# A change to a kernel

A Trainium2 kernel in raw Bass. Each change is traced through the code before it is run; then its result is given, and at the end why.

## The inputs

From the reference program:

~~~python
D_MODEL = 2048
BATCH = 1
SEQ = 256
DEPTH = 1
ATTN_HEADS = 8
HEAD_DIM = 128
ATTN_WIDTH = ATTN_HEADS * HEAD_DIM
CONV_WIDTH = D_MODEL // 2
CONV_K = 3
MOBA_BLOCK = 256
MOBA_TOP_K = 3
QUERY_CHUNK = 64
D_FF = 4 * D_MODEL
PLE_DIM = 256
RMS_EPS = 1e-6
IN_SIZES = (ATTN_WIDTH, ATTN_WIDTH, ATTN_WIDTH, CONV_WIDTH, CONV_WIDTH, CONV_WIDTH, D_MODEL, D_MODEL)
IN_COLS = sum(IN_SIZES)
N_MIXERS = 2
N_META = 16
CONV_WIDTH_2 = 31
HEAD_DIM_2 = 64
N_HEADS = D_MODEL // HEAD_DIM_2
N_KV_HEADS = N_HEADS // 8
GROUP = N_HEADS // N_KV_HEADS
WINDOW = 128
BLOCK = 128
N_BUCKETS = 32
MAX_DISTANCE = 128
D_FF_2 = ((8 * D_MODEL + 3 * 256 - 1) // (3 * 256)) * 256
QKV_WIDTH = (N_HEADS + 2 * N_KV_HEADS) * HEAD_DIM_2
LN_EPS = 1e-5
NEG_INF = -1e30
_drawn_inputs = setup_inputs
def setup_inputs(seed=0):
    out = dict(first_inputs(seed))
    for name, value in second_inputs(seed + 1).items():
        if name != "x":
            out[name + "_2"] = value
    return out
def setup_inputs(seed=0):
    import zlib
    import numpy as np
    out = dict(_drawn_inputs(seed))
    spreads = {}
    factors = {'g_q': 8.0,
     'g_k': 8.0,
     'g_ple': 8.0,
     'conv_b_in_2': 4.461,
     'conv_b_dw_2': 2.784,
     'conv_ln_g_2': 4.317,
     'conv_ln_b_2': 4.998,
     'conv_b_out_2': 3.063,
     'norm_mix_pre_2': 4.579,
     'norm_mix_post_2': 5.173,
     'norm_ffn_pre_2': 4.368,
     'norm_ffn_post_2': 6.367}
    for name, (base, spread) in spreads.items():
        noise = np.random.default_rng([zlib.crc32(name.encode()), seed]).standard_normal(out[name].shape)
        drawn = base * np.exp(spread * noise) if base else spread * noise
        out[name] = jnp.asarray(drawn.astype(out[name].dtype))
    for name, factor in factors.items():
        out[name] = (out[name] * factor).astype(out[name].dtype)
    return out
~~~

## The kernel

This version passes the check below. Parts that the changes do not touch are left out, as marked.

~~~python
from contextlib import ExitStack
import concourse.bass as bass
from concourse import mybir
F32 = mybir.dt.float32
F32R = mybir.dt.float32r
ALU = mybir.AluOpType
ACT = mybir.ActivationFunctionType
AX_X = mybir.AxisListType.X
ds = bass.ds
P = 128
D = 2048
T = 256
KT = D // P
# ... lines 14 to 16 left out
FF1 = 4 * D
PLE = 256
META = 16
TM = T + META
# ... lines 21 to 24 left out
NEG = -1e30
RING = 4
UNIT = 1024
HPW = 256
# ... lines 29 to 35 stand in the diff
CENTRE_TILES = 4
FIRST_CENTRED = 14
OUT_POOL = ((0, 0), (1, 0), (2, 1))
OUT_DVE = ((2, 0), (3, 0), (3, 1), (0, 1), (1, 1))
TURNED = ((0, 0), (1, 0), (2, 0), (3, 0), (2, 1), (3, 1), (0, 1), (1, 1))
XSLOTS = 4
def plan():
# ... lines 43 to 46 left out
    sizes += [("gate", 8, 4), ("conv2", 16, 4), ("out2", 8, 4)]
    for r, pairs in enumerate((8, 8, 6)):
        sizes += [(f"glu{r}", 2 * pairs, 4), (f"back{r}", 8, pairs // 2)]
    at, hp, unit = {}, 0, 0
    for name, n, per in sizes:
        at[name] = (hp, unit)
# ... lines 53 to 55 left out
def two_block_kernel(nc, io, out):
    at, _, UNITS = plan()
    with ExitStack() as ctx:
        def sb(name, shape, dt=F32, where=ctx):
            return where.enter_context(nc.sbuf_tensor(name, shape, dt))
        def sem(name):
            return ctx.enter_context(nc.semaphore(name))
        r = sb("r", [P, KT, T])
        A = sb("A", [P, KT, 2 * TM], F32R)
        B = sb("B", [P, KT, 2 * T], F32R)
# ... lines 66 to 72 left out
        acc = sb("acc", [P, 2 * T])
        var = sb("var", [P, 2 * T])
        root = sb("root", [P, 2 * T])
        rstd = sb("rstd", [P, TM])
# ... lines 77 to 80 left out
        taps2 = sb("taps2", [P, KT, TAPS2])
# ... lines 82 to 84 left out
            S = sb("S", [P, 3 * P], F32, early)
# ... lines 86 to 91 left out
        gp = ctx.enter_context(nc.psum_tensor("gp", [P, 4, 512], F32))
        xp = ctx.enter_context(nc.psum_tensor("xp", [P, 4, 512], F32))
        ones = ones_r[:].bitcast(F32)
# ... lines 95 to 120 left out
        cin2 = area(0, KT, LEN2)
        V = area(KT * LEN2, KT, T)
        U = area(KT * LEN2 + KT * T, KT, T)
        F = area(0, KT, T)
        diag_at = KT * LEN2 + KT * T
        diag_last = area(diag_at, PE_LAST, P)
        centre, minus_centre = var[:, T:2 * T], xp[:, 1, 0:T]
# ... lines 128 to 130 left out
        rt = work[:, KT * T:KT * T + 2 * D].rearrange("p (a d) -> p a d", a=2)
        ot = work[:, KT * T + 2 * D:KT * T + 4 * D].rearrange("p (a d) -> p a d", a=2)
        table_ahead = work[:, 12800:12803]
        post_rstd = xp[:, 1, 0:T]
        first_r = [gp[:, 2, 0:T], gp[:, 3, 0:T]]
# ... lines 136 to 141 left out
        def by_token(bank):
            return xp[:, bank, T:T + 8].rearrange("p (a t) -> p a t", t=2)
        vec = {}
        for row, name in enumerate(["g_mix", "g_mlp", "g_ple"]):
            vec[name] = (0, 16 * row)
        vec["b_in"], vec["b_dw"], vec["ln_g"], vec["ln_b"] = (0, 48), (0, 80), (0, 96), (0, 112)
# ... lines 148 to 153 stand in the diff
            return sum(DVE_END - first_tap(k) for k in range(i))
        def col(name, i):
            half, c = vec[name]
            return gv[:, half, ds(c + i, 1)]
        loaded = [sem(f"loaded{i}") for i in range(RING)]
        hi_ready, lo_ready, unit_used = sem("hi_ready"), sem("lo_ready"), sem("unit_used")
        cross_out, evacuated = sem("cross_out"), sem("evacuated")
        x_loaded = [sem(f"x_loaded{i}") for i in range(4)]
        v_loaded, late_loaded, gain_loaded = sem("v_loaded"), sem("late_loaded"), sem("gain_loaded")
        consts, consts0 = sem("consts"), sem("consts0")
# ... lines 164 to 170 stand in the diff
        r_updated, r_hi, r_ready = sem("r_updated"), sem("r_hi"), sem("r_ready")
        qk_sq, qk_sum, qk_var, qk_ln, qk_root = sem("qk_sq"), sem("qk_sum"), sem("qk_var"), sem("qk_ln"), sem("qk_root")
        qk_newton, qk_rstd, qk_hat, vh_ready = sem("qk_newton"), sem("qk_rstd"), sem("qk_hat"), sem("vh_ready")
        scored, masked, maxed, neg_max, expd = sem("scored"), sem("masked"), sem("maxed"), sem("neg_max"), sem("expd")
# ... lines 175 to 188 left out
        c2_normed, c2_sig, c2_pad = sem("c2_normed"), sem("c2_sig"), sem("c2_pad")
        tap_done, v_ready, last_halves = sem("tap_done"), sem("v_ready"), sem("last_halves")
        diag_ready, diag_last_ready, pe_tapped = sem("diag_ready"), sem("diag_last_ready"), sem("pe_tapped")
        seeded = sem("seeded")
        first_added, centre_sum, centre_ready, bias_ready = (sem("first_added"), sem("centre_sum"), sem("centre_ready"),
                                                             sem("bias_ready"))
# ... lines 195 to 215 left out
        W = {n: tiles(io[n]) for n in ("w_in", "w_attn_out", "w_conv_out", "w_o", "w_up", "w_down", "w_ple_gate",
# ... lines 217 to 220 left out
        def _(sp):
            def load(n, slot, src, first=False):
                if not first:
                    sp.wait_ge(lo_ready, n - RING + 1)
                dst = stage[:, slot, :].rearrange("p (k n) -> p k n", k=src.shape[1])
                sp.dma_start(dst, src).then_inc(loaded[slot], 16)
# ... lines 227 to 244 left out
            win = W["w_in"]
            xv = io["x"].rearrange("b (a p) d -> p (b a) d", p=P)
            for c in range(4):
                sp.dma_start(xt[:, :, 512 * c:512 * c + 512], xv[:, :, 512 * c:512 * c + 512]).then_inc(x_loaded[c], 16)
                load(c, c, win[:, 4 * c:4 * c + 4, 0:HPW], first=True)
# ... lines 250 to 255 left out
            half_panels("attn_out", W["w_attn_out"])
            half_panels("conv_out", W["w_conv_out"])
            sp.wait_ge(cb_mul, 4)
            sp.dma_start(p_raw, io["p"].rearrange("a b (k p) d -> p (a b k) d", p=P)).then_inc(late_loaded, 16)
            sp.wait_ge(vh_ready, HEADS)
            sp.dma_start(meta_raw, io["meta_tokens_2"]).then_inc(late_loaded, 16)
            panels("w_o", W["w_o"], 4, 0)
            with sp.Fori(0, 1) as _it:
                for u in range(4):
                    load(at["ple"][1] + u, u, W["w_ple_proj"][:, 0:2, 512 * u:512 * u + 512])
            with sp.Fori(0, 4) as rnd:
                with sp.Fori(0, 4) as it:
                    for j in range(2):
                        panel(at["up0"][1] + 64 * rnd + 8 * it + 4 * j, 0, W["w_up"], 0, KT,
                              rnd * D + it * (2 * HPW) + j * HPW)
                with sp.Fori(0, 4) as it:
                    for j in range(2):
                        for u in range(4):
# ... lines 274 to 285 stand in the diff
                if n == 8:
                    panels(f"back{rnd}", W["ffn_w_down_2"], 4, 0, row0=rnd * KT)
                else:
                    n0 = at["back2"][1]
                    with sp.Fori(0, 2) as it:
                        for j in range(4):
                            panel(n0 + 12 * it + 3 * j, 3 * j, W["ffn_w_down_2"], 2 * KT, 12, (4 * it + j) * HPW)
            def store(block, signal, n):
                c, t = block
                sp.wait_ge(signal, n)
                sp.dma_start(out.rearrange("b (a p) d -> p (b a) d", p=P)[:, t, 512 * c:512 * c + 512],
# ... lines 297 to 305 left out
            sp.wait_ge(stored, 16 * 8)
        @block.tensor
        def _(pe):
            def step(hp, j, n0, M, kt0=0, units=4, slot0=0, ready=None, after=None, single=False, hi_first=False, mid=None):
                for u in range(units):
                    slot = (slot0 + u) % RING
                    pe.wait_ge(hi_ready if hi_first else lo_ready, n0 + u + 1)
                    if u == 0 and not (isinstance(hp, int) and hp == 0):
                        pe.wait_ge(evacuated, XSLOTS + hp - 1)
                    for k in range(4):
# ... lines 316 to 319 left out
                        elif ready and k % 2 == 0:
                            pe.wait_ge(ready[0], ready[1] + ready[2] * u + ready[2] // 2 * (k // 2 + 1))
                        kt = kt0 + 4 * u + k
                        first, last = u == 0 and k == 0, u == units - 1 and k == 3
                        for m in range(2):
                            c = k * HPW + m * P
                            hi, lo = whi[:, slot, c:c + P], wlo[:, slot, c:c + P]
                            bank = gp[:, 2 * j + m, :]
                            nc.tensor.matmul(bank.rearrange("p (a t) -> p a t", a=2), hi, both_parts(M, kt),
                                             start=first, stop=False)
                            if not hi_first:
                                done = nc.tensor.matmul(bank[:, T:2 * T], lo, M[:, kt, 0:T], start=False, stop=last)
                    if hi_first:
                        pe.wait_ge(lo_ready, n0 + u + 1)
                        for k in range(4):
                            for m in range(2):
                                c = k * HPW + m * P
                                done = nc.tensor.matmul(gp[:, 2 * j + m, T:2 * T], wlo[:, slot, c:c + P], M[:, kt0 + 4 * u + k, 0:T],
                                                        start=False, stop=u == units - 1 and k == 3)
                    done.then_inc(unit_used, 1)
# ... lines 340 to 342 left out
            def body(phase, it, M, ready, hooks=None, kt0=0, single=False, hi_first=False, mid=None):
                hp0, n0 = at[phase]
                for j in range(2):
                    after = {u - 4 * j: f for u, f in (hooks or {}).items() if u // 4 == j}
# ... lines 347 to 355 stand in the diff
                    for i, src in enumerate(srcs):
                        c = column(t)
                        done = nc.tensor.matmul(xp[:, bank, c:c + 1], src[:, t * P:t * P + P], sums_of,
                                                start=(i == 0), stop=(i == len(srcs) - 1))
                return done
            def spread(n, o):
                for t in range(2):
                    pe.wait_ge(diag_made, 2 * n + t + 1)
                    done = nc.tensor.matmul(o[:, t * P:t * P + P], ones, token_diag[:, t * P:t * P + P], start=True, stop=True)
                done.then_inc(rstd_spread, 1)
            def keep_busy(n, bank):
                for _ in range(n):
                    nc.tensor.matmul(bank[:, 0:P], ones, ones, start=True, stop=True)
            pe.wait_ge(consts, 3)
            keep_busy(4, gp[:, 0, :])
            pe.wait_ge(gain_loaded, 16)
            nc.tensor.transpose(xp[:, 1, 0:KT], first_gain, ident[0:KT, 0:KT]).then_inc(vec_turned, 1)
            def turn_x(c):
# ... lines 374 to 376 left out
                if c == 3:
                    pe.wait_ge(h1_ready, 4)
                    pe.wait_ge(evacuated, 1)
                for kk in range(4):
                    for t in range(2):
                        kt = 4 * c + kk
                        done = nc.tensor.transpose(x_home(c)[:, kk, t * P:t * P + P], xt[:, t, kt * P:kt * P + P], ident[:])
                    if kk % 2:
                        done.then_inc(x_turned, 1)
            keep_busy(2, gp[:, 0, :])
# ... lines 387 to 439 left out
            for k in range(KT):
                done = nc.tensor.transpose(xp[:, 3, k * TAPS2:(k + 1) * TAPS2], taps_raw[:, k * P:k * P + P],
                                           ident[0:TAPS2, 0:TAPS2])
            done.then_inc(vec_turned, 1)
# ... lines 444 to 464 left out
            for k in range(KT):
                done = nc.tensor.transpose(xp[:, 2, k * META:(k + 1) * META], meta_raw[:, k * P:k * P + P],
                                           ident[0:META, 0:META])
            done.then_inc(late_turned, 1)
# ... lines 469 to 471 left out
            nc.tensor.matmul(xp[:, 1, 0:META], ones, meta_acc, start=True, stop=True).then_inc(meta_sum, 1)
            pe.wait_ge(p_ready, 1)
            hp0, n0 = at["ple"]
            for u in range(4):
                pe.wait_ge(lo_ready, n0 + u + 1)
                for j in range(2):
                    pair = 2 * u + j
                    if pair < 4:
                        pe.wait_ge(evacuated, XSLOTS + hp0 - 1 + pair // 2)
                    else:
                        pe.wait_ge(ple_out, pair - 3)
                    for m in range(2):
                        o = gp[:, pair % 4, m * T:m * T + T]
                        for k in range(2):
# ... lines 486 to 488 left out
                            done = nc.tensor.matmul(o, wlo[:, u, c:c + P], pT[:, k, 0:T], start=False, stop=(k == 1))
                    done.then_inc([ple_half, unit_used][j], 1)
# ... lines 491 to 502 left out
            def conv2(i, j, after=None):
                hp0, n0 = at["conv2"]
                for u in range(4):
# ... lines 506 to 516 stand in the diff
                        nc.tensor.matmul(o, hi, A[:, kt, TM:2 * TM], start=False, stop=False)
                        done = nc.tensor.matmul(o, lo, A[:, kt, 0:TM], start=False, stop=last)
                    done.then_inc(unit_used, 1)
                    for f in (after or {}).get(u, ()):
                        f()
            def taps(i, half, free=True, seed=True):
                def f():
                    pe.wait_ge(evacuated, XSLOTS + at["conv2"][0] + i + 1)
                    pe.wait_ge(diag_ready, PE_TAPS * i + PE_TAPS)
                    if seed:
                        pe.wait_ge(seeded, i + 1)
                    if free:
                        pe.wait_ge(v_ready, i - 1)
                    for a in range(PE_TAPS):
                        t = DVE_END + a
                        done = nc.tensor.matmul(xp[:, 2 + half, 0:T], diag[:, PE_TAPS * half + a, :],
                                                cin2[:, ds(i, 1), t:t + T].rearrange("p k t -> p (k t)"),
                                                start=(a == 0), stop=(a == PE_TAPS - 1))
                    done.then_inc(pe_tapped, 1)
                return f
            def sum_for_centre():
                pe.wait_ge(first_added, 1)
                pe.wait_ge(var_ready, 4)
                nc.tensor.matmul(xp[:, 0, 0:T], ones, acc[:, 0:T], start=True, stop=False)
                nc.tensor.matmul(xp[:, 0, 0:T], ones, acc[:, T:2 * T], start=False, stop=True).then_inc(centre_sum, 1)
            conv2(0, 0, {3: [lambda: column_sums(3)]})
            for i in range(1, 8):
                conv2(i, i % 2, {2 if i == 1 else 1: [taps(i - 1, (i - 1) % 2, free=i >= 3)],
                                 3: [sum_for_centre] if i == 6 else []})
            with pe.Fori(4, 7) as half:
# ... lines 547 to 551 left out
            pe.wait_ge(evacuated, XSLOTS + at["conv2"][0] + 16)
            pe.wait_ge(diag_last_ready, PE_LAST)
            pe.wait_ge(v_ready, 14)
            for a in range(PE_LAST):
                t = DVE_LAST + a
                done = nc.tensor.matmul(xp[:, 3, 0:T], diag_last[:, a, :], cin2[:, KT - 1, t:t + T],
                                        start=(a == 0), stop=(a == PE_LAST - 1))
            done.then_inc(pe_tapped, 1)
# ... lines 560 to 567 left out
            token_sums(2, lambda t: 4 + 2 * t + 1, [cross[:, 1, :]]).then_inc(stat_ready, 1)
            nc.tensor.matmul(xp[:, 0, 0:T], ones, V[:, KT - 1, :], start=False, stop=True).then_inc(last_sum, 1)
# ... lines 570 to 573 left out
            pe.wait_ge(acc_ready, 45)
# ... lines 575 to 578 left out
            token_sums(0, lambda t: 3 * t + 2, [root[:, T:2 * T]]).then_inc(stat_ready, 1)
# ... lines 580 to 590 left out
            def turn_r(t, o, tiles_of):
                for c in tiles_of:
                    for k in range(4):
                        done = nc.tensor.transpose(o[:, c, k * P:k * P + P], r[:, 4 * c + k, t * P:t * P + P], ident[:])
                done.then_inc(r_turned, 1)
# ... lines 596 to 602 left out
            def last_panel(t):
                a = t * P
                for m in range(2):
                    o = gp[:, 2 + t, m * T:m * T + T].rearrange("p (a t) -> p a t", a=2)
                    for u in range(3):
                        slot = (21 + u) % RING
                        pe.wait_ge(lo_ready, n0 + 21 + u + 1)
                        if t == 0 and m == 0 and u == 0:
                            pe.wait_ge(evacuated, XSLOTS + hp0 + 6)
                            pe.wait_ge(rt_copied, 1)
                        for k in range(4):
                            kt, c = 4 * u + k, k * HPW + m * P
                            done = nc.tensor.matmul(o, whi[:, slot, c:c + P], both_parts(B, kt)[:, :, a:a + P],
                                                    start=kt == 0, stop=kt == 11)
                            if t == 0:
                                done = nc.tensor.matmul(xp[:, 3, m * T:m * T + T], wlo[:, slot, c:c + P], B[:, kt, 0:T],
                                                        start=kt == 0, stop=kt == 11)
                done.then_inc(half_done, 1)
            def half_sums(t):
# ... lines 622 to 628 left out
                for m in range(2):
                    done = nc.tensor.matmul(gp[:, 0, 2 * t + 1:2 * t + 2], root[:, m * T + t * P:m * T + t * P + P], sums_of,
                                            start=(m == 0), stop=(m == 1))
                done.then_inc(stat_ready, 1)
            def turn_f(t, c):
                for k in range(4):
                    done = nc.tensor.transpose(xp[:, c, k * P:k * P + P], F[:, 4 * c + k, t * P:t * P + P], ident[:])
# ... lines 636 to 660 left out
        def _(act):
# ... lines 662 to 670 left out
            def take_cross(hp, j, units_done, waited=None, bias=None):
# ... lines 672 to 675 left out
                else:
                    for m in range(2):
                        last = nc.scalar.activation(cross[:, m, :], gp[:, 2 * j + m, T:2 * T], ACT.Identity, bias=bias(m))
# ... lines 679 to 698 left out
            def diagonal_of_tokens(k):
                act.wait_ge(rstd_ready, k + 1)
                for t in range(2):
                    nc.scalar.activation(token_diag[:, t * P:t * P + P], ident[:], ACT.Copy,
                                         scale=tok[:, 3, t:t + 1]).then_inc(diag_made, 1)
            def apply_gain(src, gain, k, h, done):
# ... lines 705 to 708 left out
                for m in range(2):
                    t = src[:, ds(2 * h + m, 1), :]
                    last = nc.scalar.activation(t, t, ACT.Copy, scale=col(gain, 2 * h + m))
# ... lines 712 to 716 left out
            def hi_of_x(c, half):
                act.wait_ge(x_turned, 2 * c + half + 1)
                for kk in (2 * half, 2 * half + 1):
                    nc.scalar.activation(A[:, 4 * c + kk, 0:T], x_home(c)[:, kk, :], ACT.Copy,
                                         scale=col("g_mix", 4 * c + kk)).then_inc(x_hi, 1)
# ... lines 722 to 826 left out
            nc.scalar.activation(pT[:, :, 0:T], xp[:, 1, :].rearrange("p (k t) -> p k t", k=2), ACT.Copy).then_inc(late_hi, 1)
            nc.scalar.activation(metaT[:].rearrange("p k t -> p (k t)"), xp[:, 2, 0:KT * META], ACT.Copy).then_inc(late_hi, 1)
            def hi_of_r(c0, M, gain, hp, meta=0):
                act.wait_ge(r_updated, c0 + hp + 1)
                for m in range(2):
                    nc.scalar.activation(part(M, 0, 2 * hp + m, 1, meta), r[:, ds(2 * hp + m, 1), :], ACT.Copy,
                                         scale=col(gain, 2 * hp + m)).then_inc(r_hi, 1)
# ... lines 834 to 840 left out
            for u in range(4):
                for j in range(2):
                    pair = 2 * u + j
                    act.wait_ge(*[(ple_half, u + 1), (unit_used, n0 + u + 1)][j])
                    nc.scalar.activation(PP[:, 2 * pair:2 * pair + 2, :], gp[:, pair % 4, :].rearrange("p (m t) -> p m t", m=2),
                                         ACT.Copy).then_inc(ple_out, 1)
# ... lines 847 to 851 left out
            nc.scalar.activation(root[:, T:TM], var[:, T:TM], ACT.Ln).then_inc(meta_act, 1)
            act.wait_ge(meta_act, 1)
            nc.scalar.activation(root[:, T:TM], root[:, T:TM], ACT.Exp, scale=-0.5).then_inc(meta_act, 1)
            def ffn1(rnd, last):
                hp0, n0 = at["up0"]
                with act.Fori(0, 4) as it:
                    for j in range(2):
# ... lines 859 to 862 left out
                        nc.scalar.activation(part(A, 0, 4 * it + 2 * j, 2), s[:, j, :, 0:T], ACT.Copy).then_inc(up_hi, 1)
# ... lines 864 to 882 left out
            nc.scalar.activation(A[:, :, 0:META], metaT, ACT.Copy).then_inc(meta_hi, 1)
# ... lines 884 to 901 left out
            def gates(i):
                act.wait_ge(c2_normed, i + 1)
                nc.scalar.activation(s[:, i % 2, 0, :], gp[:, 2 * (i % 2) + 1, 0:TM], ACT.Sigmoid,
                                     bias=col("b_in", KT + i)).then_inc(c2_sig, 1)
            def diagonals(i):
                if i >= 2:
                    act.wait_ge(pe_tapped, i - 1)
                for a in range(PE_TAPS):
                    nc.scalar.activation(diag[:, PE_TAPS * (i % 2) + a, :], ident[:], ACT.Copy,
                                         scale=taps2[:, i, DVE_END + a:DVE_END + a + 1]).then_inc(diag_ready, 1)
            def last_diagonals(a, b):
                for t in range(a, b):
                    nc.scalar.activation(diag_last[:, t, :], ident[:], ACT.Copy,
                                         scale=taps2[:, KT - 1, DVE_LAST + t:DVE_LAST + t + 1]).then_inc(diag_last_ready, 1)
            def bias_minus_centre(i):
                if i > FIRST_CENTRED:
                    act.wait_ge(tap_done, taps_before(i - 1) + 1)
                nc.scalar.activation(minus_centre, centre, ACT.Identity, scale=-1.0, bias=col("b_dw", i)).then_inc(bias_ready, 1)
            def seed(i):
                act.wait_ge(evacuated, XSLOTS + at["conv2"][0] + i + 1)
                if i >= 2:
# ... lines 923 to 928 stand in the diff
                    act.wait_ge(ln_sq_added, h - 1)
                nc.scalar.activation(tile_squares[h % 2].rearrange("p (m t) -> p m t", m=2), V[:, 2 * h:2 * h + 2, :],
                                     ACT.Square).then_inc(ln_sq, 1)
            def last_squares_of_v(i):
                act.wait_ge(v_ready, i + 1)
                act.wait_ge(ln_sq_added, 6)
                nc.scalar.activation(cross[:, i - 14, :], V[:, i, :], ACT.Square).then_inc(ln_sq, 1)
            squares_at = {8: (0,), 9: (1,), 10: (2,), 11: (3,), 13: (4,), 15: (5,)}
            n0 = at["conv2"][1]
            act.wait_ge(meta_ready, 1)
            for i in range(16):
# ... lines 940 to 943 left out
                if i >= 1:
                    gates(i - 1)
                if i == 7:
                    act.wait_ge(centre_sum, 1)
                    nc.scalar.activation(centre, xp[:, 0, 0:T], ACT.Copy, scale=1.0 / (CENTRE_TILES * P)).then_inc(centre_ready, 1)
# ... lines 949 to 951 left out
                elif i >= 1:
                    seed(i - 1)
                hi(1)
# ... lines 955 to 966 stand in the diff
            nc.scalar.activation(table_ahead[:, 1:2], ones_r[:, 0:1].bitcast(F32), ACT.Sqrt)
            last_squares_of_v(15)
            act.wait_ge(last_sum, 1)
            nc.scalar.activation(v_mean, xp[:, 0, 0:T], ACT.Copy, scale=1.0 / D).then_inc(mean_ready, 1)
# ... lines 971 to 973 left out
            def silu(kt, o):
                nc.scalar.activation(o, V[:, kt, :], ACT.Silu, scale=col("ln_g", kt), bias=col("ln_b", kt)).then_inc(ln_silu, 1)
            for kt in range(2):
                act.wait_ge(ln_normed, kt + 1)
                silu(kt, xp[:, kt, 0:T])
                act.wait_ge(ln_silu, kt + 1)
                nc.scalar.activation(part(A, 0, kt, 1), xp[:, kt, 0:T].unsqueeze(1), ACT.Copy).then_inc(ln_hi, 1)
            for c in range(1, 8):
# ... lines 982 to 987 left out
                nc.scalar.activation(part(A, 0, 2 * c, 2), ln_home(c), ACT.Copy).then_inc(ln_hi, 2)
# ... lines 989 to 1009 left out
            act.wait_ge(unit_used, n + 4)
            act.wait_ge(evacuated, XSLOTS + hp0 + 7)
# ... lines 1012 to 1014 left out
            for m in range(2):
                act.wait_ge(*[(half_added, 1), (evacuated, XSLOTS + hp0 + 8)][m])
# ... lines 1017 to 1022 left out
            for m in range(2):
                act.wait_ge(first_sum, m + 1)
                nc.scalar.activation(part(A, 0, m, 1), first_r[m].unsqueeze(1), ACT.Copy, scale=col("ffn_pre", m)).then_inc(r_hi, 1)
            for h in range(1, 8):
# ... lines 1027 to 1029 left out
                for m in range(2):
                    nc.scalar.activation(gained_r(h)[:, m, :], r[:, 2 * h + m, :], ACT.Copy,
                                         scale=col("ffn_pre", 2 * h + m)).then_inc(post_gained, 1)
                act.wait_ge(post_gained, 2 * h)
                nc.scalar.activation(part(A, 0, 2 * h, 2), gained_r(h), ACT.Copy).then_inc(r_hi, 2)
            for m in range(2):
                nc.scalar.activation(r[:, m, :], first_r[m], ACT.Copy).then_inc(first_kept, 1)
# ... lines 1037 to 1043 left out
            def glu_high(c, it, gate):
                act.wait_ge(glu_mul, 2 * c + 2)
                nc.scalar.activation(B[:, ds(2 * it, 2), 0:T], gate, ACT.Copy).then_inc(glu_hi, 1)
# ... lines 1047 to 1065 left out
            nc.scalar.activation(rt[:, 0, :], xp[:].rearrange("p b f -> p (b f)"), ACT.Copy).then_inc(rt_copied, 1)
# ... lines 1067 to 1090 left out
            def last_gain(t):
                act.wait_ge(last_sq, t + 2)
                for m in range(2):
                    f = F[:, KT - 2 + m, t * P:t * P + P]
                    last = nc.scalar.activation(f, f, ACT.Copy, scale=col("ffn_post", KT - 2 + m))
# ... lines 1096 to 1099 left out
            def scaled_block(i):
# ... lines 1101 to 1103 left out
                nc.scalar.activation(ot[:, t, 512 * c:512 * c + 512], xp[:, c, :], ACT.Copy,
                                     scale=tok[:, 3, t:t + 1]).then_inc(scaled, 1)
# ... lines 1106 to 1120 left out
        def _(dve):
            def take_lo(n, slot):
                dve.wait_ge(hi_ready, n + 1)
                nc.vector.tensor_tensor(wlo[:, slot, :], stage[:, slot, :], whi[:, slot, :].bitcast(F32),
                                        ALU.subtract).then_inc(lo_ready, 1)
# ... lines 1126 to 1181 left out
            for c in range(4):
                for kk in range(4):
                    kt = 4 * c + kk
# ... lines 1185 to 1283 left out
            def beside_taps(i, it, first_unit):
                units = dict(beside(i))
# ... lines 1286 to 1313 left out
            def conv_out_tail(hp, h, j):
# ... lines 1315 to 1317 left out
                nc.vector.tensor_tensor(t, t, GC[:, ds(2 * h, 2), :], ALU.mult).then_inc(gc_y, 1)
                dve.wait_ge(gc_y, h + 1)
                dve.wait_ge(ga_y, 8)
                nc.vector.tensor_tensor(t, t, GA[:, ds(2 * h, 2), :], ALU.add).then_inc(merged, 1)
# ... lines 1322 to 1359 left out
            nc.vector.tensor_scalar(var[:, T:TM], xp[:, 1, 0:META], 4.0 / D, 4.0 * RMS_EPS, ALU.mult, ALU.add).then_inc(meta_var, 1)
            def ffn1(rnd, last):
# ... lines 1362 to 1375 left out
                with dve.Fori(0, 4) as it:
                    for j in range(2):
                        convert(n0 + 64 * rnd + 8 * it + 4 * j)
                        update_r(hp0 + 16 * rnd + 2 * it + j, 2 * it + j, j, 8, B if last else None, "g_ple")
# ... lines 1380 to 1382 left out
            def gate_tail(hp, it, j):
                h, t, rr = 2 * it + j, s[:, j, :, 0:T], r[:, ds(4 * it + 2 * j, 2), :]
                add_up(hp, j, t)
                nc.vector.tensor_tensor(t, t, by_rstd(), ALU.mult).then_inc(gate_normed, 1)
                if j or not isinstance(it, int) or it:
                    lo_of_r(16, A, "mix_pre", h - 1, META)
                dve.wait_ge(gate_sig, h + 1)
                nc.vector.tensor_tensor(t, t, PP[:, ds(4 * it + 2 * j, 2), :], ALU.mult).then_inc(gate_mul, 1)
# ... lines 1391 to 1402 left out
            take_lo(n + 4 + RING + 3, 3)
            variance(3, 3, RMS_EPS)
            dve.wait_ge(c2_pad, 1)
            n2 = at["conv2"][1]
            def scaled_pair(i):
# ... lines 1408 to 1424 stand in the diff
                    o, x, w = bank[:, T - T * (t % 2):2 * T - T * (t % 2)], cin2[:, i, t:t + T], taps2[:, i, t:t + 1]
                    if t - 2 >= t0:
# ... lines 1427 to 1434 stand in the diff
            def both_sums(i, bank, n, signal):
# ... lines 1436 to 1454 stand in the diff
            dve.wait_ge(stat_ready, 5)
            mean_sq, v = tok[:, 0, :], by_token(3)[:, 1, :]
            nc.vector.tensor_reduce(tok[:, 0:2, :], xp[:, 2, 0:8].rearrange("p (b t a) -> p b t a", b=2, t=2), AX_X,
                                    ALU.add).then_inc(sums_folded, 1)
            dve.wait_ge(sums_folded, 1)
            nc.vector.scalar_tensor_tensor(mean_sq, mean_sq, 4.0 / D ** 2, mean_sq, ALU.mult, ALU.mult).then_inc(mean_sq_taken, 1)
            dve.wait_ge(mean_sq_taken, 1)
            nc.vector.scalar_tensor_tensor(v, tok[:, 1, :], 4.0 / D, mean_sq, ALU.mult, ALU.subtract).then_inc(var_ready, 1)
            token_newton_step(4, 0, 3)
            def ln_scale(kt, n):
                v = V[:, kt:kt + n, :]
                dve.wait_ge(mean_taken, kt // 2 + 1)
                nc.vector.tensor_tensor(v, v, ln_rstd.unsqueeze(1).broadcast_to([P, n, T]), ALU.mult).then_inc(ln_normed, 1)
            def ln_low(kt, o):
                n = o.shape[1]
                dve.wait_ge(ln_hi, kt + n)
                nc.vector.tensor_tensor(part(A, 1, kt, n), o, part(A, 0, kt, n).bitcast(F32), ALU.subtract).then_inc(ln_ready, n)
# ... lines 1472 to 1490 left out
            for m in range(2):
                dve.wait_ge(*[(half_crossed, 1), (cross_out, hp0 + 8 - no_cross[0])][m])
                nc.vector.tensor_tensor(U[:, KT - 2 + m, :], gp[:, 2 + m, 0:T], cross[:, m, :],
                                        ALU.add).then_inc([half_added, evacuated][m], 1)
            dve.wait_ge(stat_ready, 6)
# ... lines 1496 to 1498 left out
            nc.vector.tensor_scalar(v, total, 4.0 / D, 4.0 * RMS_EPS, ALU.mult, ALU.add).then_inc(var_ready, 1)
# ... lines 1500 to 1606 left out
            def token_total(t):
                dve.wait_ge(stat_ready, 8 + t)
                nc.vector.tensor_reduce(w[t], gp[:, 0, 2 * t:2 * t + 2], AX_X, ALU.add).then_inc(token_var, 1)
            def token_scale(t):
                dve.wait_ge(token_var, 2 * t + 1)
                nc.vector.tensor_scalar(v[t], w[t], 4.0 / D, 4.0 * RMS_EPS, ALU.mult, ALU.add).then_inc(token_var, 1)
# ... lines 1613 to 1643 left out
            nc.vector.tensor_copy(rt[:, 1, 0:512], gp[:, 0, :]).then_inc(rt_rest, 1)
# ... lines 1645 to 1651 left out
        def _(pool):
# ... lines 1653 to 1662 left out
            for c in (0, 2):
                last = nc.gpsimd.affine_select(out=mask[:, c * P:c * P + P], in_=mask[:, c * P:c * P + P],
                                               compare_op=ALU.is_ge, fill=NEG, base=0, pattern=[[-1, P]],
                                               channel_multiplier=1)
            last.then_inc(consts, 1)
            def clear(n):
                if n:
                    pool.wait_ge(stat_ready, n)
                nc.gpsimd.memset(acc[:], 0.0).then_inc(acc_ready, 1)
            def two(x):
                return x[:, :].rearrange("p (m t) -> p m t", m=2)
            def add_squares(k, h, src, nsq, steps=1):
                nc.gpsimd.tensor_tensor(two(sq), src, src, ALU.mult).then_inc(squared, 1)
                pool.wait_ge(squared, nsq + h + 1)
# ... lines 1677 to 1686 stand in the diff
                if not isinstance(h, int) or h >= 1:
                    pool.wait_ge(qk_sum, h)
                x = qkv[:, 0:2, ds(h, 1), :].rearrange("p a h t -> p (a h) t")
                nc.gpsimd.tensor_tensor(two(sq), x, x, ALU.mult).then_inc(qk_sq, 1)
# ... lines 1691 to 1704 left out
            def values(h):
                if not isinstance(h, int) or h >= 1:
                    pool.wait_ge(turned, h)
                pool.wait_ge(qkv_ready, 12)
                nc.gpsimd.tensor_copy(vh[:].unsqueeze(1), qkv[:, 2, ds(h, 1), :]).then_inc(vh_ready, 1)
# ... lines 1710 to 1717 left out
                refine(h)
            values(HEADS - 1)
            def squares_of_r(k, c0, nsq):
                clear(k)
# ... lines 1722 to 1727 stand in the diff
            nc.gpsimd.memset(rstd[:, 0:META], 1.0)
            mt, my, mv = sq[:, 0:META], root[:, T:TM], var[:, T:TM]
            pool.wait_ge(meta_act, 2)
            nc.gpsimd.tensor_tensor(mt, my, my, ALU.mult).then_inc(meta_step, 1)
# ... lines 1732 to 1737 left out
            half, c = vec["mix_pre"]
            nc.gpsimd.tensor_tensor(metaT, metaT, gv[:, half, c:c + KT].unsqueeze(2).broadcast_to([P, KT, META]),
# ... lines 1740 to 1744 left out
            nc.gpsimd.tensor_tensor(A[:, :, TM:TM + META], metaT, A[:, :, 0:META].bitcast(F32), ALU.subtract).then_inc(meta_ready, 1)
            squares_of_r(3, 40, 24)
            pool.wait_ge(gate_mul, 8)
            nc.gpsimd.memset(cin2[:, :, 0:PAD2], 0.0).then_inc(c2_pad, 1)
            def take_lo(n, slot):
                pool.wait_ge(hi_ready, n + 1)
                nc.gpsimd.tensor_tensor(wlo[:, slot, :], stage[:, slot, :], whi[:, slot, :].bitcast(F32),
                                        ALU.subtract).then_inc(lo_ready, 1)
            n0 = at["conv2"][1]
            pool.wait_ge(lo_ready, n0 + RING)
            def add_first():
                pool.wait_ge(v_ready, CENTRE_TILES)
                pool.wait_ge(stat_ready, 4)
                nc.gpsimd.tensor_tensor(two(acc), V[:, 0:2, :], V[:, 2:4, :], ALU.add).then_inc(first_added, 1)
            def take_centre(h):
                pool.wait_ge(centre_ready, 1)
                pool.wait_ge(v_ready, 2 * h + 2)
                v = V[:, 2 * h:2 * h + 2, :]
                nc.gpsimd.tensor_tensor(v, v, centre.unsqueeze(1).broadcast_to([P, 2, T]), ALU.subtract).then_inc(centred, 1)
            def add_v(h):
                pool.wait_ge(v_ready, 2 * h + 2)
                v = V[:, 2 * h:2 * h + 2, :]
                pool.wait_ge(centred, h + 1)
                if h == 3:
                    nc.gpsimd.tensor_tensor(two(acc), V[:, 4:6, :], v, ALU.add).then_inc(ln_v_added, 1)
                else:
                    pool.wait_ge(ln_v_added, h - 3)
                    nc.gpsimd.tensor_tensor(two(acc), two(acc), v, ALU.add).then_inc(ln_v_added, 1)
# ... lines 1773 to 1778 left out
                      8: {1: [lambda: take_centre(2)], 3: [lambda: add_sq(0)]}, 9: {3: [lambda: add_sq(1)]},
                      10: {0: [lambda: take_centre(3)], 3: [lambda: add_sq(2)]}, 11: {0: [lambda: add_v(3)], 3: [lambda: add_sq(3)]},
                      12: {0: [lambda: take_centre(4)], 3: [lambda: add_v(4)]}, 13: {3: [lambda: add_sq(4)]},
                      14: {0: [lambda: take_centre(5)], 3: [lambda: add_v(5)]}, 15: {1: [lambda: add_sq(5)]}}
# ... lines 1783 to 1789 stand in the diff
            add_v(6)
            add_sq(6)
            pool.wait_ge(ln_v_added, 4)
            nc.gpsimd.tensor_tensor(acc[:, 0:T], acc[:, 0:T], acc[:, T:2 * T], ALU.add).then_inc(ln_folded, 1)
# ... lines 1794 to 1797 left out
            nc.gpsimd.tensor_tensor(acc[:, 0:T], acc[:, 0:T], V[:, KT - 2, :], ALU.add).then_inc(ln_folded, 1)
            pool.wait_ge(ln_sq, 8)
            nc.gpsimd.tensor_tensor(sq[:, 0:T], sq[:, 0:T], cross[:, 0, :], ALU.add).then_inc(ln_folded, 1)
            pool.wait_ge(mean_ready, 1)
            for h in range(8):
                if h == 2:
# ... lines 1804 to 1809 stand in the diff
                add_squares(4, h, U[:, 2 * h:2 * h + 2, :], 32, 2 if h == 6 else 1)
            pool.wait_ge(lo_ready, at["glu0"][1] + RING - 1)
            take_lo(at["glu0"][1] + RING - 1, RING - 1)
# ... lines 1813 to 1815 left out
                nc.gpsimd.tensor_tensor(o, o, U[:, 2 * h:2 * h + 2, :], ALU.add).then_inc(r_updated, 1)
            clear(6)
            for h in range(8):
# ... lines 1819 to 1824 stand in the diff
                add_squares(6, h, F[:, 2 * h:2 * h + 2, :], 39, 2 if h == 6 else 1)
            nc.gpsimd.tensor_tensor(acc[:, 0:T], acc[:, 0:T], acc[:, T:2 * T], ALU.add).then_inc(acc_folded, 1)
            for i, (c, t) in enumerate(OUT_POOL):
# ... lines 1828 to 1830 left out
_INS = ["x", "p", "g_mix", "w_in", "g_q", "g_k", "w_conv", "w_attn_out", "w_conv_out", "w_o", "g_mlp", "w_up", "w_down",
        "g_ple", "w_ple_gate", "w_ple_proj", "meta_tokens_2", "conv_w_in_2", "conv_b_in_2", "conv_w_dw_2", "conv_b_dw_2",
        "conv_ln_g_2", "conv_ln_b_2", "conv_w_out_2", "conv_b_out_2", "norm_mix_pre_2", "norm_mix_post_2",
        "norm_ffn_pre_2", "norm_ffn_post_2", "ffn_w_gate_2", "ffn_w_up_2", "ffn_w_down_2"]
def kernel(**inputs):
# ... lines 1836 to 1841 left out
    for name in _INS:
        a = _np.ascontiguousarray(inputs[name])
        arrays[f"in_{name}"] = a
        io[name] = nc.dram_tensor(f"in_{name}", a.shape, _mybir.dt.from_np(a.dtype), kind="ExternalInput").ap()
    out = nc.dram_tensor("out_0", (1, T, D), F32, kind="ExternalOutput").ap()
# ... lines 1847 to 1849 left out
~~~

## The check

Each version is built for the chip and then run in the instruction-level simulator with its race detector on. The run must end, and the outputs must be finite and agree with the reference within bounds. A version can fail by a data race, a semaphore race, a deadlock, NaN or inf, wrong values, a read of memory that it has not written, or a refusal by the build. The simulator fills memory that was never written with NaN and refuses most reads of bytes that still belong to an earlier tile.

## Change 1, to the kernel above

~~~diff
--- before.py
+++ after.py
@@ -29,7 +29,7 @@
 PAD2 = TAPS2 - 1 - META
 LEN2 = PAD2 + META + T
 PE_TAPS = 2
-PE_LAST = 21
+PE_LAST = 23
 DVE_END = TAPS2 - PE_TAPS
 DVE_LAST = TAPS2 - PE_LAST
 REST = 15
@@ -148,6 +148,8 @@
         for row, name in enumerate(["b_out", "mix_pre", "mix_post", "ffn_pre", "ffn_post"]):
             vec[name] = (1, 16 * row)
         vec["g_q"], vec["g_k"], vec["w_conv"] = (1, 80), (1, 81), (1, 82)
+        def unit_of_tile(u, last):
+            return (8 * (u % 2), 1 - u // 2) if last else (8 * (u // 2), u % 2)
         def first_tap(i):
             return 1 if i < FIRST_CENTRED else 0
         def taps_before(i):
@@ -164,7 +166,7 @@
         x_turned, x_hi, h1_ready = sem("x_turned"), sem("x_hi"), sem("h1_ready")
         early_hi, acc_folded = sem("early_hi"), sem("acc_folded")
         vec_turned, vec_ready = sem("vec_turned"), sem("vec_ready")
-        acc_ready, squared = sem("acc_ready"), sem("squared")
+        acc_ready, squared, sums_of_two = sem("acc_ready"), sem("squared"), sem("sums_of_two")
         stat_ready, var_ready, root_ready = sem("stat_ready"), sem("var_ready"), sem("root_ready")
         inverse_ready = sem("inverse_ready")
         newton, rstd_ready = sem("newton"), sem("rstd_ready")
@@ -274,12 +276,16 @@
                             load(at["down0"][1] + 64 * rnd + 8 * it + 4 * j + u, u,
                                  W["w_down"][:, ds(rnd * KT + 4 * u, 4), ds(it * (2 * HPW) + j * HPW, HPW)])
             panels("gate", W["w_ple_gate"], 4, 0)
-            with sp.Fori(0, 8) as it:
+            def tile_units(it, j, last=False):
+                for u in range(4):
+                    k0, half = unit_of_tile(u, last)
+                    load(at["conv2"][1] + 8 * it + 4 * j + u, u,
+                         W["conv_w_in_2"][:, k0:k0 + 8, ds((2 * it + j) * P + half * D, P)])
+            with sp.Fori(0, 7) as it:
                 for j in range(2):
-                    for u in range(4):
-                        k0 = 8 * (u // 2)
-                        load(at["conv2"][1] + 8 * it + 4 * j + u, u,
-                             W["conv_w_in_2"][:, k0:k0 + 8, ds((2 * it + j) * P + (u % 2) * D, P)])
+                    tile_units(it, j)
+            tile_units(7, 0)
+            tile_units(7, 1, last=True)
             panels("out2", W["conv_w_out_2"], 4, 0)
             for rnd, n in enumerate((8, 8, 6)):
                 pairs(f"glu{rnd}", W["ffn_w_gate_2"], rnd * D, W["ffn_w_up_2"], rnd * D, n)
@@ -347,9 +353,8 @@
                     step(hp0 + 2 * it + j, j, n0 + 8 * it + 4 * j, M, kt0, ready=ready, after=after,
                          single=single and j == 0, hi_first=hi_first, mid=mid if j == 0 else None)
             def column_sums(k):
-                pe.wait_ge(acc_ready, 9 * (k + 1))
-                nc.tensor.matmul(xp[:, 0, 0:T], ones, acc[:, 0:T], start=True, stop=False)
-                nc.tensor.matmul(xp[:, 0, 0:T], ones, acc[:, T:2 * T], start=False, stop=True).then_inc(stat_ready, 1)
+                pe.wait_ge(sums_of_two, min(k, 4) + 1)
+                nc.tensor.matmul(xp[:, 0, 0:T], ones, acc[:, 0:T], start=True, stop=True).then_inc(stat_ready, 1)
             sums_of = ones_r[:, 0:1].bitcast(F32)
             def token_sums(bank, column, srcs):
                 for t in range(2):
@@ -506,11 +511,12 @@
                     pe.wait_ge(lo_ready, n0 + 4 * i + u + 1)
                     if u == 0:
                         pe.wait_ge(evacuated, XSLOTS + hp0 + i - 1)
-                    o = gp[:, 2 * j + u % 2, 0:TM]
+                    k0, half = unit_of_tile(u, isinstance(i, int) and i == 15)
+                    o = gp[:, 2 * j + half, 0:TM]
                     for k in range(8):
-                        kt = 8 * (u // 2) + k
+                        kt = k0 + k
                         first, last = kt == 0, kt == KT - 1
-                        if u % 2 == 0:
+                        if half == 0:
                             pe.wait_ge(r_ready, 32 + kt + 1)
                         hi, lo = whi[:, u, k * P:k * P + P], wlo[:, u, k * P:k * P + P]
                         nc.tensor.matmul(o, hi, A[:, kt, 0:TM], start=first, stop=False)
@@ -923,6 +929,9 @@
                     act.wait_ge(v_ready, i - 1)
                 nc.scalar.activation(xp[:, 2 + i % 2, T:2 * T], cin2[:, i, 0:T], ACT.Identity, scale=taps2[:, i, 0:1],
                                      bias=col("b_dw", i)).then_inc(seeded, 1)
+            def second_seed():
+                act.wait_ge(evacuated, XSLOTS + at["conv2"][0] + 16)
+                nc.scalar.activation(gp[:, 0, 0:T], cin2[:, KT - 1, 1:1 + T], ACT.Copy, scale=taps2[:, KT - 1, 1:2]).then_inc(seeded, 1)
             def squares_of_v(h):
                 act.wait_ge(centred, h + 1)
                 if h >= 2:
@@ -955,12 +964,14 @@
                 diagonals(i)
                 for h in squares_at.get(i, ()):
                     squares_of_v(h)
+                if i == 15:
+                    gates(15)
                 hi(2)
                 if i >= 1:
                     last_diagonals(min(2 * i - 2, PE_LAST), min(2 * i, PE_LAST))
                 if i == 15:
-                    gates(15)
                     bias_minus_centre(15)
+                    second_seed()
                 hi(3)
             squares_of_v(6)
             last_squares_of_v(14)
@@ -1408,17 +1419,22 @@
                 dve.wait_ge(unit_used, n2 + 4 * i + 4)
                 g = gp[:, 2 * (i % 2):2 * (i % 2) + 2, 0:TM]
                 nc.vector.tensor_tensor(g, g, rstd[:].unsqueeze(1).broadcast_to([P, 2, TM]), ALU.mult).then_inc(c2_normed, 1)
+            def scaled_half(half, units, n):
+                dve.wait_ge(unit_used, n2 + 4 * 15 + units)
+                g = gp[:, 2 + half, 0:TM]
+                nc.vector.tensor_tensor(g, g, rstd[:], ALU.mult).then_inc(c2_normed, 1)
             def gated(i):
                 dve.wait_ge(c2_sig, i + 1)
+                if i == 15:
+                    dve.wait_ge(c2_normed, 17)
                 nc.vector.scalar_tensor_tensor(cin2[:, i, PAD2:LEN2], gp[:, 2 * (i % 2), 0:TM], col("b_in", i),
                                                s[:, i % 2, 0, :], ALU.add, ALU.mult).then_inc(evacuated, 1)
-            def taps(i, a, b, bank, n=DVE_END, pe_first=True):
+            def taps(i, a, b, bank, n=DVE_END):
                 t0, done = first_tap(i), taps_before(i)
                 last_odd = n - 1 - n % 2
                 if a == t0:
                     dve.wait_ge(evacuated, XSLOTS + at["conv2"][0] + i + 1)
-                    if pe_first:
-                        dve.wait_ge(pe_tapped, i + 1)
+                    dve.wait_ge(pe_tapped, i + 1)
                     if i >= FIRST_CENTRED:
                         dve.wait_ge(bias_ready, i - FIRST_CENTRED + 1)
                 for t in range(a, b):
@@ -1427,8 +1443,6 @@
                         dve.wait_ge(tap_done, done + t - 2 - t0 + 1)
                     if t == 0:
                         nc.vector.scalar_tensor_tensor(o, x, w, minus_centre, ALU.mult, ALU.add).then_inc(tap_done, 1)
-                    elif t == 1 and not pe_first:
-                        nc.vector.tensor_scalar(o, x, w, None, ALU.mult).then_inc(tap_done, 1)
                     else:
                         nc.vector.scalar_tensor_tensor(V[:, i, :] if t == last_odd else o, x, w, o,
                                                        ALU.mult, ALU.add).then_inc(tap_done, 1)
@@ -1436,19 +1450,37 @@
                 dve.wait_ge(tap_done, taps_before(i) + n - first_tap(i))
                 nc.vector.tensor_tensor(V[:, i, :], bank[:, T:2 * T], V[:, i, :], ALU.add).then_inc(signal, 1)
             for i in range(16):
-                scaled_pair(i)
-                if i >= 1:
+                if i < 15:
+                    scaled_pair(i)
+                    if i >= 1:
+                        taps(i - 1, REST, REST + 2, xp[:, 2 + (i - 1) % 2, :])
+                    gated(i)
+                else:
+                    scaled_half(0, 4, 17)
+                    gated(i)
                     taps(i - 1, REST, REST + 2, xp[:, 2 + (i - 1) % 2, :])
-                gated(i)
                 if i >= 1:
                     taps(i - 1, REST + 2, DVE_END, xp[:, 2 + (i - 1) % 2, :])
                     both_sums(i - 1, xp[:, 2 + (i - 1) % 2, :], DVE_END, v_ready)
-                if i < 15:
+                if i < 14:
                     taps(i, first_tap(i), REST, xp[:, 2 + i % 2, :])
+                elif i == 14:
+                    taps(14, 0, REST // 2, xp[:, 2, :])
+                    scaled_half(1, 2, 16)
+                    taps(14, REST // 2, REST, xp[:, 2, :])
             no_cross[0] = 16
-            last = gp[:, 0, :]
-            taps(15, 0, DVE_LAST, last, DVE_LAST, pe_first=False)
-            both_sums(15, last, DVE_LAST, last_halves)
+            last, done = gp[:, 0, :], taps_before(15)
+            dve.wait_ge(bias_ready, 2)
+            dve.wait_ge(seeded, 15)
+            last_odd = DVE_LAST - 1 - DVE_LAST % 2
+            for t in (0, *range(2, DVE_LAST)):
+                o, x, w = last[:, T - T * (t % 2):2 * T - T * (t % 2)], cin2[:, KT - 1, t:t + T], taps2[:, KT - 1, t:t + 1]
+                if t >= 2 and t != 3:
+                    dve.wait_ge(tap_done, done + max(t - 2, 1))
+                nc.vector.scalar_tensor_tensor(V[:, KT - 1, :] if t == last_odd else o, x, w, o if t else minus_centre,
+                                               ALU.mult, ALU.add).then_inc(tap_done, 1)
+            dve.wait_ge(tap_done, done + DVE_LAST - 1)
+            nc.vector.tensor_tensor(V[:, KT - 1, :], last[:, T:2 * T], V[:, KT - 1, :], ALU.add).then_inc(last_halves, 1)
             dve.wait_ge(last_halves, 1)
             dve.wait_ge(pe_tapped, 16)
             nc.vector.tensor_tensor(V[:, KT - 1, :], xp[:, 3, 0:T], V[:, KT - 1, :], ALU.add).then_inc(v_ready, 1)
@@ -1677,10 +1709,14 @@
                 pool.wait_ge(acc_ready, 9 * k + h + 1)
                 nc.gpsimd.tensor_tensor(acc[:], acc[:], sq[:], ALU.add).then_inc(acc_ready, steps)
                 pool.wait_ge(acc_ready, 9 * k + h + 1 + steps)
+            def add_halves(k):
+                pool.wait_ge(acc_ready, 9 * k + 9)
+                nc.gpsimd.tensor_tensor(acc[:, 0:T], acc[:, 0:T], acc[:, T:2 * T], ALU.add).then_inc(sums_of_two, 1)
             clear(0)
             for h in range(8):
                 pool.wait_ge(evacuated, h // 2 + 1)
                 add_squares(0, h, r[:, 2 * h:2 * h + 2, :], 0)
+            add_halves(0)
             nc.gpsimd.memset(cin[:, :, 0:2], 0.0).then_inc(consts, 1)
             def squares(h):
                 pool.wait_ge(qkv_ready, 8)
@@ -1722,6 +1758,7 @@
                 with pool.Fori(0, 8) as h:
                     pool.wait_ge(r_updated, c0 + h + 1)
                     add_squares(k, h, r[:, ds(2 * h, 2), :], nsq)
+                add_halves(k)
             pool.wait_ge(late_hi, 2)
             nc.gpsimd.tensor_tensor(meta_sq, metaT, metaT, ALU.mult).then_inc(meta_step, 1)
             squares_of_r(1, 0, 8)
@@ -1783,7 +1820,8 @@
             nc.gpsimd.memset(sq[:], LN_EPS * D / (2 * P))
             for i in range(16):
                 for u in range(RING):
-                    take_lo(n0 + RING + 4 * i + u, u)
+                    if i < 15 or u < 3:
+                        take_lo(n0 + RING + 4 * i + u, u)
                     for f in beside.get(i, {}).get(u, ()):
                         f()
             take_centre(6)
@@ -1804,6 +1842,7 @@
                     pool.wait_ge(newton, 9)
                 v = V[:, 2 * h:2 * h + 2, :]
                 nc.gpsimd.tensor_tensor(v, v, v_mean.unsqueeze(1).broadcast_to([P, 2, T]), ALU.subtract).then_inc(mean_taken, 1)
+            take_lo(n0 + RING + 63, 3)
             clear(5)
             for h in range(7):
                 pool.wait_ge(evacuated, XSLOTS + at["out2"][0] + h + 1)
@@ -1819,6 +1858,7 @@
                 pool.wait_ge(post_sq, h + 1)
                 pool.wait_ge(acc_ready, 9 * 5 + h + 1)
                 nc.gpsimd.tensor_tensor(two(acc), two(acc), U[:, 2 * h:2 * h + 2, :], ALU.add).then_inc(acc_ready, 1)
+            add_halves(5)
             clear(7)
             for h in range(7):
                 pool.wait_ge(r_updated, 63 + h + 1)
~~~

### Trace

1. The diff, hunk by hunk.
- `PE_LAST` 21 → 23, so `DVE_LAST` 10 → 8 and `diag_last` grows.
- `unit_of_tile` added: (k0, half) per weight unit.
- New semaphore `sums_of_two`.
- SP: tiles 0..14 of conv2 load as before; tile 15 in a new order.
- `column_sums` waits `sums_of_two` and reads only `acc[:, 0:T]`.
- `conv2` on PE uses `unit_of_tile`.
- ACT: `second_seed` writes gp bank 0; `gates(15)` moves before `hi(2)`; `second_seed` goes before `hi(3)`.
- DVE: `scaled_half`, new order for tiles 14 and 15, hand-written taps of tile 15.
- Pool: `add_halves`; the lo of unit n0+67 moves behind the mean loop.

2. Size of `diag_last`. TAPS2 = 31, META = 16, so PAD2 = 14 and LEN2 = 286. `diag_at` = 16·286 + 16·256 = 8672. 23·128 = 2944 ends at 11616, inside the U area (to 12768) and below `table_ahead` at 12800. Lines 128-130, which may place neighbours, are left out. Diagonals: `min(2*i - 2, 23)` to `min(2*i, 23)` gives 22..23 at i=12, so 23 increments arrive for `diag_last_ready, PE_LAST`. PE covers t = 8..30 and DVE 0..7: all 31 taps.

3. Do loader and consumer agree on tile 15? Normal tile: u=0..3 → (0,0),(0,1),(8,0),(8,1). Last: (0,1),(8,1),(0,0),(8,0). SP loads column 15·P + half·D with the same k0. PE writes `gp[:, 2 + half]`, bank 3 first for u=0,1, then bank 2 for u=2,3. `first` is kt==0 and `last` is kt==15, so each bank gets one start and one stop. PE picks the order through `isinstance(i, int) and i == 15`; `conv2(15, ...)` lies in lines 547-551, left out, but the printed loop `pe.Fori(4, 7)` over pairs ends at tile 13. In ordinary tiles nothing moves.

4. `c2_normed`. Tiles 0..14 give 15. `scaled_half(1, 2, 16)` waits for unit_used n2+62, when bank 3 is complete, and gives 16. `gates(15)` waits 16 and reads bank 3. `scaled_half(0, 4, 17)` waits n2+64 and gives 17; `gated(15)` waits `c2_normed, 17`, closing the same-engine read of bank 2, and c2_sig 16. PE writes bank 2 while DVE and ACT use bank 3. The Trainium skill's PSUM page puts collisions at bank × quadrant; these banks differ.

5. Can ACT, DVE, PE and Pool block one another around tile 15? DVE in its i=14 trip runs taps(14, 0..7): it needs pe_tapped 15 and bias_ready 1. The PE taps of tile 14 wait for evacuated of gated(14), diag_ready 30 and v_ready 13. Bias 14 comes from ACT trip 15, whose `gates(14)` needs only c2_normed 15. All of those are earlier. DVE then waits unit_used 62; units 60 and 61 have lo from Pool trip 14. ACT reaches `gates(15)` after `squares_of_v(5)`, which needs centred 6 from Pool trip 14 (v_ready 12). Then `hi(2)`, then `bias_minus_centre(15)` on tap_done taps_before(14)+1 = 393, given by DVE's first tap of tile 14. `second_seed` waits gated(15), which needs units 60..63 and c2_sig 16, both before it. No cycle closes.

6. Pool in trip 15 does u=0..2 (units 64..66) and no longer waits for hi of 67. It goes on to centre, sums and mean. `mean_ready` comes from ACT after `last_sum`, which does not need lo of 67. PE needs lo 67 only for the fourth unit of out2. No block.

7. `second_seed` memory. It writes `gp[:, 0, 0:T]` after evacuated +16; gated(14), the last reader of bank 0, precedes that on the same in-order counter. It reads cin2 columns 1..256 of tile 15, filled by gated(15) and the pad. ACT writing fp32 to PSUM is legal. Seeds: tiles 0..13 give 14, tiles 14 and 15 use the bias path, so `seeded, 15` is this seed. DVE waits it before its first bank 0 write, so ACT and DVE do not share the bank.

8. Tile 15 taps by hand. done = 14·28 + 29 = 421. t=0 writes the upper half from minus_centre after bias_ready 2. t=2 waits done+1 (t=0). t=3 reads the seed, no tap wait needed. t=4 waits +2 (t=2); t=5 waits +3 (t=3); t=6 waits +4 (t=4); t=7 waits +5 (t=5) and writes V since last_odd = 7. The final wait is done+7, with exactly seven taps issued. Upper half holds 0,2,4,6; V holds 1,3,5,7. The sum is right.

9. Folded column sums. acc_ready: round 0 ends at 9, `add_halves(0)` waits 9 → sums_of_two 1. Rounds 1 and 3 are printed as `squares_of_r`; the call for round 2 is left out. By round 3 the total is 4 if round 2 uses it too (its nsq of 16 fits between 8 and 24). Round 4 reaches 45 and is summed through token sums, unfolded by this helper. Round 5: `clear(6)` gives 46, eight adds give 54, `add_halves(5)` waits 9·5+9 = 54 → 5, and `min(5, 4) + 1` = 5. The next `clear(7)` waits stat_ready 7, after PE has read acc. The matmul of the folded half alone equals the earlier two matmuls.

10. Does acc's in-place fold race the preceding add? `add_halves` waits the last acc_ready, so the GPSIMD cross-instruction dependency is covered as well.

11. Deferred `take_lo(n0 + RING + 63, 3)`. Its hi wait is inside the function. SP's load of unit 71 waits lo_ready for unit 67's count, so stage slot 3 is kept if the counter rises in unit order. Could DVE raise lo_ready for unit 68 first? Earlier, mean_taken ordered Pool's lo of 67 ahead of DVE; now Pool issues it after mean_taken 8. The load of 68 waits only for unit 64's lo and whi slot 0 only for PE's use of 64. An explicit DVE wait on lo_ready would settle it. DVE's conversions of out2 and the wait before them are in lines 1472-1490, left out, so this is neither closed nor proven.

12. Weighing. Counts, banks, tap chains and the new seed close on printed lines. The riskiest new access in print is the ACT write to gp bank 0, closed by `dve.wait_ge(seeded, 15)` and the evacuated wait. The remaining risk is the lo_ready hand-over between Pool and DVE, which would be a semaphore race if no hidden wait orders it. The forecast is a pass, with that reserve.

Verdict before the run: it passes the check (chance of passing: 62 in 100).

### Result

The version passed the check. It also gave the right result on a Trainium2 chip.

## Why change 1 passed

A near version failed with a data race:

~~~text
PsumBankConflict: PSUM bank conflict (core 0): DVE WRITE(gp) and the earlier Activation WRITE(gp) both use PSUM bank 0, partitions 0-31, and nothing orders them: the earlier instruction is Activation instruction #1045 and engine DVE is only synchronized with Activation instructions through #1044.
Prior Instruction I-11383 : ACT Activation wait:S[evacuated]>=156 out=[dt.float32@gp_set:[[2048, 128], [1, 256]]] in=[dt.float32@work_set+4291:[[12804, 128], [1, 256]], 0, dt.float32@taps2_set+466:[[496, 128], [1, 1]], 0] func=ActivationFunctionType.Copy  update:S[seeded]++1
[cut]
~~~

From that version to this one:

~~~diff
--- before.py
+++ after.py
@@ -1472,10 +1472,9 @@
             last, done = gp[:, 0, :], taps_before(15)
             dve.wait_ge(bias_ready, 2)
+            dve.wait_ge(seeded, 15)
             last_odd = DVE_LAST - 1 - DVE_LAST % 2
             for t in (0, *range(2, DVE_LAST)):
                 o, x, w = last[:, T - T * (t % 2):2 * T - T * (t % 2)], cin2[:, KT - 1, t:t + T], taps2[:, KT - 1, t:t + 1]
-                if t == 3:
-                    dve.wait_ge(seeded, 15)
-                elif t >= 2:
+                if t >= 2 and t != 3:
                     dve.wait_ge(tap_done, done + max(t - 2, 1))
                 nc.vector.scalar_tensor_tensor(V[:, KT - 1, :] if t == last_odd else o, x, w, o if t else minus_centre,
~~~

The easiest break is PSUM bank 0 of `gp`. `second_seed` on ACT writes its lower columns, `gp[:, 0, 0:T]`, while DVE's first tap of tile 15 (t=0) writes the upper columns of the same bank. The columns are disjoint, but the skill's PSUM page guards a bank × quadrant, not addresses, and says disjoint columns of one bank collide.

`dve.wait_ge(bias_ready, 2)` does not cover this, because `bias_minus_centre(15)` is issued just before `second_seed`. It is likely the #1044 of the message, while the seed is #1045. The message prints the seed's input at work offset 4291 (15·286 + 1), its `evacuated` wait at 156 and its update of `seeded`. It does not print the DVE instruction, which is likely t=0.

In the near version `seeded, 15` was awaited only at t == 3, after t=0 and t=2 had written bank 0. That orders the seed before its first read but does not protect the bank. This version waits before the loop, so every tap follows the seed. ACT itself waits for `gated(15)`, whose increment follows DVE's `gated(14)` read of bank 0. Seven taps then raise `tap_done` from 421 to 428, the count awaited.

The trace in hindsight. The forecast was right. Step 7 decided it, naming the wait that the near version lacked in that place. Step 2 has false words, "DVE 0..7": the loop `(0, *range(2, DVE_LAST))` gives DVE seven taps, 0 and 2..7, and ACT's seed supplies tap 1. Step 8 has the seven right. Step 11's open doubt, whether DVE can raise `lo_ready` for unit 68 before Pool raises it for 67, is settled for the simulator: its detector reported no race. The chip run adds only a right result. Steps 3, 5, 9 and 11 rested partly on left-out lines: the `conv2(15, ...)` call, the first centred bias, round 2, and DVE's out2 conversions.

To carry over. When a second engine is given a PSUM write beside an existing accumulation, place the wait before the first access to that bank, not before the first read of the new value, even if the columns are disjoint.
